# A change to a kernel

A Trainium2 kernel in Tile. Each change is traced through the code before it is run; then its result is given, and at the end why.

## The inputs

From the reference program:

~~~python
D_MODEL = 1024
BATCH = 1
SEQ = 1024
DEPTH = 1
DEC_BATCH = 8
DEC_SEQ = 1
PAST_LEN = 2048
PAGE_SIZE = 128
HEAD_DIM = 64
HEADS_PER_GROUP = 4
DIL_GROUPS = ((128, 1), (512, 4), (2048, 16))
N_HEADS_A = HEADS_PER_GROUP * len(DIL_GROUPS)
D_ATTN = N_HEADS_A * HEAD_DIM
D_GMLP = 512
GMLP_GROUPS = 4
GMLP_GROUP_DIM = D_GMLP // GMLP_GROUPS
CHUNK = 128
D_FF = 2816
N_ADA = 9
EPS = 1e-6
IN_SPLITS = (D_ATTN, 2 * D_ATTN, 3 * D_ATTN, 3 * D_ATTN + D_GMLP, 3 * D_ATTN + 2 * D_GMLP,
             3 * D_ATTN + 2 * D_GMLP + D_MODEL)
D_IN = 3 * D_ATTN + 2 * D_GMLP + 2 * D_MODEL
kernel_name = "hybrid_dilated_attn_gmlp_macaron_decode"
_first_inputs = setup_inputs
_narrow_inputs = setup_inputs
~~~

The reference program's inputs, by name, type and shape:

~~~text
x_prompt: float32 [1, 1024, 1024]
x_sample: float32 [8, 1, 1024]
c_prompt: float32 [1, 1024]
c_sample: float32 [8, 1024]
cache_kv_g0: float32 [1, 8, 128, 2, 4, 64]
cache_kv_g1: float32 [1, 8, 512, 2, 4, 64]
cache_kv_g2: float32 [1, 8, 2048, 2, 4, 64]
ada_w: float32 [1, 1024, 9216]
ada_b: float32 [1, 9216]
norm_g: float32 [1, 3, 1024]
ffn1_up: float32 [1, 1024, 5632]
ffn1_down: float32 [1, 2816, 1024]
w_in: float32 [1, 1024, 5376]
w_branch_a: float32 [1, 768, 1024]
w_branch_b: float32 [1, 512, 1024]
w_out: float32 [1, 1024, 1024]
v_ln_g: float32 [1, 512]
v_ln_b: float32 [1, 512]
w_spatial: float32 [1, 4, 128, 128]
b_spatial: float32 [1, 4, 128]
ffn2_up: float32 [1, 1024, 5632]
ffn2_down: float32 [1, 2816, 1024]
final_g: float32 [1024]
~~~

## The kernel

This version passes the check below. Parts that the changes do not touch are left out, as marked.

~~~python
from collections import deque
from contextlib import ExitStack
import numpy as np
import concourse.bass as bass
from concourse import mybir
from concourse._compat import with_exitstack
FT = mybir.dt.float32
FR = mybir.dt.float32r
AF = mybir.ActivationFunctionType
ALU = mybir.AluOpType
AX = mybir.AxisListType
D = 1024
KD = 8
NP = 1024
NS = 8
NT = NP + NS
DFF = 2816
NF = 22
PARTS = (6, 4, 4, 4, 4)
QW = 258
CW = 344
PW = 516
LS = (128, 512, 2048)
DIL = (1, 4, 16)
EPS = 1e-6
COL = dict(q=0, k=768, v=1536, u=2304, vb=2816, ga=3328, gb=4352)
# ... lines 27 to 35 left out
    same = (i[None, :] // 64) == (i[:, None] // 64)
# ... lines 37 to 45 left out
    def __init__(self, hi, lo, wc):
        self.hi, self.lo, self.wc = hi, lo, wc
    def at(self, k, j):
        o = k * self.wc + j * 128
        return self.hi[:, o:o + 128], self.lo[:, o:o + 128]
@with_exitstack
def trunk(ctx: ExitStack, tc, a, o):
    nc = tc.nc
    P = 128
    PSUM = bass.MemoryType.PSUM
    mm_f = nc.tensor.matmul
    cpool = ctx.enter_context(tc.tile_pool(name="c", bufs=1))
    qp = ctx.enter_context(tc.tile_pool(name="q", bufs=16))
    rawp = ctx.enter_context(tc.tile_pool(name="raw", bufs=2))
    hip = ctx.enter_context(tc.tile_pool(name="hi", bufs=4))
    lop = ctx.enter_context(tc.tile_pool(name="lo", bufs=4))
    tp = ctx.enter_context(tc.tile_pool(name="t", bufs=7))
    sp = ctx.enter_context(tc.tile_pool(name="s", bufs=4))
    dp = ctx.enter_context(tc.tile_pool(name="d", bufs=1, space=bass.MemoryType.DRAM))
    psp = ctx.enter_context(tc.tile_pool(name="ps", bufs=1, space=PSUM))
    ctx.enter_context(tc.manual_schedule())
    uid = [0]
    def nm(s):
        uid[0] += 1
        return f"{s}{uid[0]}"
    def qb(dt=FT, name="qb"):
        return qp.tile([P, 2064], dt, tag="q", name=nm(name))
    def four(t):
        return t.rearrange("p (k t) -> p k t", k=4)
    def rows2(t):
        return t.rearrange("p (k t) -> p k t", k=2)
    def tt(dt=FT):
        return tp.tile([P, PW], dt, tag="t", name=nm("t"))
    def two(t):
        return t[:, :PW].rearrange("p (q t) -> p q t", q=2)
    def ends(t, n=4):
        return t.rearrange("p k (q t) -> p k q t", q=2)[:, :, :, 256:]
    def small(n=8):
        return sp.tile([P, 8], FT, tag="s8", name=nm("s"), bufs=6)[:, :n]
    PSB = psp.tile([P, 8, 512], FT, name="PSB")
    deal = {}
    def dealing(**kw):
        for k, v in kw.items():
            deal[k] = deque(v)
    def bank(use):
        q = deal[use]
        i = q[0]
        q.rotate(-1)
        n = dict(two=2, three=3).get(use)
        return PSB[:, i:i + n, :] if n else PSB[:, i, :]
    def ps_pt():
        return bank("pt")
    def ps_pv():
        return bank("pv")
    def ps_ms():
        return bank("ms")
    def ps_sc():
        return bank("sc")
    START = dict(sc=(4, 6, 5, 5), pt=(7,), ms=(6,), tr=(6, 7), nx=(0, 1, 2, 3))
    UPPER = dict(sc=(6,), pt=(7,), ms=(7,))
    LOWER = dict(two=(4, 0, 2), three=(4, 0), pt=(7,), pv=(6,), ms=(7,))
    MIDDLE = dict(mm=(0, 1, 2), sc=(3, 4), pt=(5,), pv=(6,), ms=(7,))
    PAIRS = dict(two=(0, 2), ms=(7,))
    dealing(**START)
    hi_q, lo_q, smp_q, ada_q = deque(), deque(), deque(), deque()
    pace = [2, 4]
    clock = [0]
    def step(q):
        while q:
            try:
                next(q[0])
                return
            except StopIteration:
                q.popleft()
    beat = [0]
    late = deque()
    def tick():
        beat[0] += 1
        for v in late:
            v[0] -= 1
        while late and late[0][0] <= 0:
            late.popleft()[1]()
        for g in list(hi_q):
            try:
                next(g)
            except StopIteration:
                hi_q.remove(g)
        if beat[0] % pace[0] == 0:
            step(lo_q)
# ... lines 135 to 137 left out
    def drain(q):
        while q:
            step(q)
    copies = deque()
    for g in range(3):
        n = (LS[g] - 1) * 512
        for b in range(NS):
            s = a[f"cache_kv_g{g}"][0, b, 1:].rearrange("r k h d -> (r k h d)")
            t = o[6 + g][0, b, :LS[g] - 1].rearrange("r k h d -> (r k h d)")
            parts = 2 if g == 2 else 1
            rows = 32 if g else 16
            s = s.rearrange("(r c) -> r c", r=rows)
            t = t.rearrange("(r c) -> r c", r=rows)
            for i in range(parts):
                w = rows // parts
                copies.append((t[i * w:(i + 1) * w], s[i * w:(i + 1) * w]))
    def pump_copy():
        if copies:
            t, s = copies.popleft()
            nc.sync.dma_start(t, s)
    slabs, ops = [], []
    def add_slab(src, nk, cols, nw):
        ids = []
        for j in range(nw):
            ids.append(len(ops))
            ops.append((len(slabs), j))
        slabs.append(dict(src=src, nk=nk, cols=cols, nw=nw, left=nw))
        return ids
    st = dict(load=0, free=0, op=0, low=0, done=0, upto=0, last=0)
    raws, born, wts_ = {}, {}, {}
    def stretch():
        marks.append((len(slabs), len(ops)))
    marks = deque()
    def open_stretch():
        st["upto"], st["last"] = marks.popleft()
        fill_loads()
    def fill_loads():
        while st["load"] < min(st["upto"], st["free"] + 2):
            i = st["load"]
            sl = slabs[i]
            raw = rawp.tile([P, 2048], FT, tag="raw", name=nm("raw"))
            nc.sync.dma_start(raw[:, :sl["nk"] * sl["cols"]].rearrange("p (k c) -> p k c", k=sl["nk"]), sl["src"])
            raws[i] = raw
            born[i] = clock[0]
            st["load"] += 1
    def advance():
        i, s = ops[st["op"]]
        sl = slabs[i]
        raw = raws[i]
        nk, cols, nw = sl["nk"], sl["cols"], sl["nw"]
        wc = cols // nw
        n = nk * wc
        hi = hip.tile([P, 1024], FR, tag="hi", name=nm("hi"))
        lo = lop.tile([P, 1024], FR, tag="lo", name=nm("lo"))
        v = raw[:, :nk * cols].rearrange("p (k c) -> p k c", k=nk)[:, :, s * wc:(s + 1) * wc]
        h3 = hi[:, :n].rearrange("p (k c) -> p k c", k=nk)
        l3 = lo[:, :n].rearrange("p (k c) -> p k c", k=nk)
        nc.scalar.activation(h3, v, AF.Copy)
        def low_part():
            nc.vector.tensor_tensor(l3, v, h3.bitcast(FT), op=ALU.subtract)
            st["low"] += 1
            sl["left"] -= 1
            if not sl["left"]:
                del raws[i]
                st["free"] += 1
                fill_loads()
        late.append([2, low_part])
        wts_[st["op"]] = Wt(hi, lo, wc)
        st["op"] += 1
    def pump():
        if st["op"] >= st["last"]:
            return
        i, s = ops[st["op"]]
        if i not in raws or clock[0] - born[i] < 2 or st["op"] - st["done"] >= 4:
            return
        advance()
    def get_wt(i):
        while st["op"] <= i:
            advance()
        while st["low"] <= i:
            late.popleft()[1]()
        return wts_[i]
    def mm_chunk(w, j, K, act, c):
        ps = bank("mm")[:, :c.stop - c.start]
        wt = get_wt(w)
        for k in range(K):
            wh, wl = wt.at(k, j)
            ah, al = act(k, c)
            mm_f(ps, wh, ah, start=(k == 0), stop=False)
            mm_f(ps, wh, al, start=False, stop=False)
            mm_f(ps, wl, ah, start=False, stop=(k == K - 1))
            if k in (2, 5) and k < K - 1:
                tick()
        return ps
    def mm_pair(w, j, K, act, p, qs=(0, 1)):
        ps = bank("two")[:, :, :QW]
        wt = get_wt(w)
        for k in range(K):
            wh, wl = wt.at(k, j)
            ah, al = act(k, p)
            for q in qs:
                h, l = ah[:, q * QW:(q + 1) * QW], al[:, q * QW:(q + 1) * QW]
                mm_f(ps[:, q, :], wh, h, start=(k == 0), stop=False)
                mm_f(ps[:, q, :], wh, l, start=False, stop=False)
                mm_f(ps[:, q, :], wl, h, start=False, stop=(k == K - 1))
            if k < K - 1 and (len(qs) == 2 or k % 2):
                tick()
        return ps
    def mm_thirds(w, j, K, act):
        ps = bank("three")[:, :, :CW]
        wt = get_wt(w)
        for k in range(K):
            wh, wl = wt.at(k, j)
            h, l = act(k)
            for c in range(3):
                cs = slice(c * CW, (c + 1) * CW)
                mm_f(ps[:, c], wh, h[:, cs], start=(k == 0), stop=False)
                mm_f(ps[:, c], wh, l[:, cs], start=False, stop=False)
                mm_f(ps[:, c], wl, h[:, cs], start=False, stop=(k == K - 1))
            if k == K // 2 - 1:
                clock[0] += 1
# ... lines 259 to 264 left out
    def run(jobs):
        for n, (ws, f) in enumerate(jobs):
            f()
            if ws:
                st["done"] += sum(all(w not in m[0] for m in jobs[n + 1:]) for w in ws)
                clock[0] += 1
                pump()
                tick()
    ada_w = a["ada_w"][0].rearrange("(k p) c -> p k c", p=128)
    def ada_load(grp, half):
        t = qb(name="ada")[:, :2048].rearrange("p (k c) -> p k c", k=4)
        nc.sync.dma_start(t, ada_w[:, half * 4:half * 4 + 4, grp * 512:(grp + 1) * 512])
        return t
    ada0, xin, XT = {}, {}, {}
    def load_ada0(grp, *halves):
        for half in halves or (0, 1):
            ada0[grp, half] = ada_load(grp, half)
    def load_x(t):
        if t % 2 == 0:
            xin[t // 2] = rows2(qb(name="xin"))
        nc.sync.dma_start(xin[t // 2][:, t % 2, :1024], a["x_prompt"][0, t * 128:(t + 1) * 128, :])
    cs_rows = rows2(qb(name="cs"))
    crow, srow = cs_rows[:9, 0, :1024], cs_rows[:8, 1, :1024]
    nc.scalar.dma_start(crow[0:1], a["c_prompt"])
    nc.sync.dma_start(crow[1:9], a["c_sample"])
    cst = cpool.tile([P, C_END], FT, name="cst")
    nc.sync.dma_start(cst[:, :C_M0], a["consts"][:, :C_M0])
    ident = cst[:, C_ID:C_ID + 128]
    rows = tt()
    nc.scalar.dma_start(rows[0:72, :128], a["ada_b"].rearrange("l (n p) -> (l n) p", p=128))
    nc.scalar.dma_start(rows[72:96, :128], a["norm_g"].rearrange("l i (n p) -> (l i n) p", p=128))
    nc.scalar.dma_start(rows[96:104, :128], a["final_g"].rearrange("(n p) -> n p", p=128))
    load_ada0(0, 0)
    nc.scalar.dma_start(srow, a["x_sample"].rearrange("b t d -> (b t) d"))
    mis = cpool.tile([P, 24], FT, name="mis")
    R0, ones, nhalf, w00 = mis[:, 0:9], mis[:, 9:10], mis[:, 10:14], mis[:, 14:18]
    nc.vector.memset(ones, 1.0)
    nc.vector.memset(nhalf, -0.5)
    MOD = cpool.tile([P, 72, 9], FT, name="MOD")
    ph = cpool.tile([P, 2048], FT, name="ph")
    RT = ph[:, 512:616]
    STT = cpool.tile([P, 3, 8, 2, 4], FT, name="STT")
    SST = cpool.tile([P, 3, 2, 2], FT, name="SST")
    QSG = [cpool.tile([P, 2, 3, 8], FT, name=f"QSG{i}") for i in range(3)]
    XS = cpool.tile([P, 8, 8], FT, name="XS")
    def rest(n):
        for _ in range(n):
            yield
    scf = ph[:, 256:512].rearrange("p (k t) -> p k t", k=8)
    ada_ps = {}
    def ada_mm(grp, k, w):
        j = k % 4
        mm_f(ada_ps[grp][32 * j:32 * j + 32, :], scf[:, k, :], w, start=(k < 4), stop=(k >= 4))
    def ada_stream():
        todo = [(g, h) for g in range(4, 18) for h in range(2)]
        got = {n: ada_load(*todo[n]) for n in range(2)}
        yield from rest(10)
        for n, (grp, half) in enumerate(todo):
            r = got.pop(n)
            if half == 0:
                ada_ps[grp] = ps_sc()
            for j in range(4):
                ada_mm(grp, half * 4 + j, r[:, j, :])
            if n + 2 < len(todo):
                got[n + 2] = ada_load(*todo[n + 2])
            if half == 1:
                hi_q.append(ada_fin(grp))
            yield from rest(15)
    def ada_fin(grp):
        ps = ada_ps.pop(grp)
        e = tt()
        nc.scalar.activation(e[:, :512], ps, AF.Copy)
        yield
        yield
        yield
        q = ps_pt()
        for b in range(4):
            nc.tensor.transpose(q[:, b * 128:(b + 1) * 128], e[:, b * 128:(b + 1) * 128], ident)
        n0 = grp * 4
        mv = MOD[:, n0:n0 + 4, :]
        qv = q.rearrange("p (b j t) -> p b t j", b=4, j=4)
        nc.vector.tensor_reduce(mv, qv[:, :, :9], axis=AX.X, op=ALU.add)
        nc.vector.tensor_tensor(mv, mv, RT[:, n0:n0 + 4, None].to_broadcast([P, 4, 9]), op=ALU.add)
        m = grp // 2
        if m % 3 == 1:
            g0 = 72 + (m // 3) * 8 + (grp % 2) * 4
            nc.vector.scalar_tensor_tensor(mv, mv, 1.0, RT[:, g0:g0 + 4, None].to_broadcast([P, 4, 9]),
                                           op0=ALU.add, op1=ALU.mult)
        elif m % 3 == 2:
            f = 0.5 if m == 5 else 0.25
            nc.vector.tensor_scalar(mv, mv, f, None, op0=ALU.mult)
    def first_mods(grp):
        ada_ps[grp] = ps_sc()
        for k in range(8):
            ada_mm(grp, k, ada0[grp, k // 4][:, k % 4, :])
            if k % 4 == 3:
                yield
    def silu_c():
        q = ps_ms()
        nc.tensor.transpose(q[:, :104], rows[:104, :128], ident[:104, :104])
        nc.vector.tensor_copy(RT, q[:, :104])
        q = ps_pt()
        for k in range(8):
            nc.tensor.transpose(q[:, k * 16:k * 16 + 9], crow[:, k * 128:(k + 1) * 128], ident[:9, :9])
        nc.vector.memset(ph[:, 256:512], 0.0)
        qv = q[:, :128].rearrange("p (k t) -> p k t", k=8)[:, :, :9]
        th = tt()
        t3 = th[:, :72].rearrange("p (k t) -> p k t", k=8)
        nc.scalar.activation(t3, qv, AF.Tanh, scale=0.5)
        nc.vector.scalar_tensor_tensor(t3, t3, 1.0, qv, op0=ALU.add, op1=ALU.mult)
        nc.vector.tensor_scalar(scf[:, :, :9], t3, 0.5, None, op0=ALU.mult)
    def row_stat(row, w, ss, n):
        for h in range(2):
            e = tt()
            v = row[:, h * 512:(h + 1) * 512]
            if h:
                nc.vector.scalar_tensor_tensor(e[:w, :512], v, 1.0, v, op0=ALU.mult, op1=ALU.mult,
                                               accum_out=ss[:w, 4 + n:5 + n])
            else:
                nc.scalar.activation(e[:w, :512], v, AF.Square, accum_out=ss[:w, n:n + 1])
    def row_rstd(ss, w, i, n):
        r = R0[:w, i:i + n]
        nc.vector.tensor_tensor(r, ss[:w, :n], ss[:w, 4:4 + n], op=ALU.add)
        nc.vector.tensor_scalar(r, r, 1.0 / D, EPS, op0=ALU.mult, op1=ALU.add)
        nc.gpsimd.tensor_tensor(r, r, nhalf[:w, :n], op=ALU.pow)
    BLOCKS = [(0, 128), (128, 128), (QW, 128), (QW + 128, 128), (256, 2), (QW + 256, 2)]
    accp = {}
    def stat_add(row, k, key, place, alone=False):
        if k == 0:
            accp[key] = [place]
            nc.scalar.activation(place, row, AF.Square)
            return
        s = tt()[:, :row.shape[-1]]
        nc.scalar.activation(s, row, AF.Square)
        if alone:
            accp[key].append(s)
        else:
            nc.gpsimd.tensor_tensor(accp[key][0], accp[key][0], s, op=ALU.add)
    def stat_pair(row, k, p):
        stat_add(row, k, p, ph[:, 1024:1540] if p == 0 else ph[:, :PW], k > 5)
    def rstd(key, blks, wait, then):
        parts = accp.pop(key)
        yield from rest(wait)
        ms = ps_ms()
        s, r = small(), small()
        for i, (b, w) in enumerate(blks):
            for n, t in enumerate(parts):
                mm_f(ms[:w, i:i + 1], t[:, b:b + w], ones, start=(n == 0), stop=(n == len(parts) - 1))
        full = sum(w == 128 for b, w in blks)
        for i0, i1, w in ((0, full, 128), (full, len(blks), 2)):
            nc.vector.tensor_scalar(s[:w, i0:i1], ms[:w, i0:i1], 1.0 / D, EPS, op0=ALU.mult, op1=ALU.add)
            nc.gpsimd.tensor_tensor(r[:w, i0:i1], s[:w, i0:i1], nhalf[:w, :i1 - i0], op=ALU.pow)
        yield from rest(then)
        return [r[:w, i:i + 1] for i, (b, w) in enumerate(blks)]
    waiting = set()
    def require(p, s=0):
        while (s, p) in waiting:
            for g in list(hi_q):
                if next(g, 0) == 0:
                    hi_q.remove(g)
    OPS, PLAIN = {}, {}
    def high(t):
        w = qb(FR, "h")
        nc.scalar.activation(four(w[:, :1032]), t, AF.Copy)
        return w
    def low(w, t):
        nc.vector.tensor_tensor(four(w[:, 1032:]), t, four(w[:, :1032]).bitcast(FT), op=ALU.subtract)
    def split_rows(p, slow):
        if not PLAIN:
            PLAIN.update((k, qb(FR, "n").rearrange("p (z t) -> p z t", z=2)) for k in range(8))
        last = None
        for k in range(8):
            t = XT[p][k // 4][:, k % 4]
            hi, lo = (PLAIN[k][:, z, p * PW:(p + 1) * PW] for z in range(2))
            nc.scalar.activation(hi, t, AF.Copy)
            if last:
                nc.vector.tensor_tensor(last[1], last[2], last[0].bitcast(FT), op=ALU.subtract)
            last = hi, lo, t
            if k % 2 or slow:
                yield
        nc.vector.tensor_tensor(last[1], last[2], last[0].bitcast(FT), op=ALU.subtract)
    def quarter(p, h, q):
        return XT[p][h][:, :, q * QW:(q + 1) * QW]
    MORE = {}
    plain_done = [True, True]
    def halves(p, h, gap, pieces=1):
        if h == 0:
            OPS[p] = [None] * 7
        t = quarter(p, h, 0)
        if pieces == 1:
            a = OPS[p][h] = high(t)
            yield from rest(gap)
            low(a, t)
        else:
            a = OPS[p][h] = qb(FR, "h")
            for k in range(0, 4, 2):
                hi, lo = (four(a[:, o_:o_ + 1032])[:, k:k + 2] for o_ in (0, 1032))
                nc.scalar.activation(hi, t[:, k:k + 2], AF.Copy)
                nc.vector.tensor_tensor(lo, t[:, k:k + 2], hi.bitcast(FT), op=ALU.subtract)
                yield
        b = high(quarter(p, h, 1))
        if h:
            OPS[p][6] = b
        else:
            MORE[p] = b
        yield from rest(gap)
        low(b, quarter(p, h, 1))
        waiting.discard((h, p))
    early = [False]
    def blend(p, gap=2):
        while p and (2, 0) in waiting:
            yield
        b11, b12, b21, b22 = (quarter(p, h, q) for h in range(2) for q in range(2))
        H = OPS[p]
        dve = nc.vector.tensor_tensor
        while not early[0] and (1, 1) in waiting:
            yield
        dve(b22, b22, b12, op=ALU.subtract)
        yield from rest(gap)
        dve(b12, b12, b11, op=ALU.subtract)
        while (1, 1) in waiting:
            yield
        H[3] = high(b22)
        yield from rest(gap)
        dve(b11, b11, b22, op=ALU.add)
        yield from rest(gap)
        H[2] = high(b11)
        low(H[3], b22)
        yield from rest(gap)
        low(H[2], b11)
        while p and not plain_done[0]:
            yield
        H[4] = high(b12)
        yield from rest(gap)
        dve(b21, b21, b11, op=ALU.subtract)
        yield from rest(gap)
        low(H[4], b12)
        while p and not plain_done[1]:
            yield
        H[5] = high(b21)
        yield from rest(gap)
        low(H[5], b21)
        waiting.discard((2, p))
    def pair_norm(i, p, b0, blocks, slow):
        x = XT[p]
        rs = yield from rstd(p, BLOCKS, 4 if blocks and p else 5, 2 if p else 3)
        for v, (b, w) in zip(rs, BLOCKS):
            mm_f(PSB[:, b0 + b // QW, b % QW:b % QW + w], v.to_broadcast([w, 128]), ident[:w, :w], start=True, stop=True)
        pb = PSB[:, b0:b0 + 2, :QW]
        sh, gp = 24 * i, 24 * i + 8
# ... lines 515 to 530 left out
    def push_norm(i, p, b0, blocks):
        waiting.add((0, p))
        if blocks and p == 0:
            waiting.update((s, p_) for s in range(3) for p_ in range(2))
        def go():
            yield from pair_norm(i, p, b0, blocks, 1 if p == 0 else 0)
            waiting.discard((0, p))
        hi_q.append(go())
    def keep_x(p, dst):
        for h in range(2):
            nc.sync.dma_start(dst[:, 4 * h:4 * h + 4, p * PW:(p + 1) * PW], XT[p][h])
    class Up:
        ACC = (0, 1, 0, 2, 0, 2, 1)
        AHEAD = 6
        PLAINS = 2
        STEPS = ((0, 0, 0), (1, 0, 1), (0, None, 2), (1, None, 3), (2, 1, 0), (3, 1, 1), (2, 6, 2), (3, 6, 3))
        def __init__(self, w, dst):
            self.w = w[0].rearrange("(k p) c -> p k c", p=128)
            self.dst = dst
            self.turns = [(n, (p,)) for n, p in ((0, 0), (1, 0), (0, 1), (1, 1))]
            self.turns += [(n, (0, 1)) for n in range(self.PLAINS, NF)]
            self.units = [(n, j) for n in range(NF) for j in range(4 if n < self.PLAINS else 7)]
            self.base = {n: self.units.index((n, 0)) for n in range(NF)}
            self.left = [4 if n < self.PLAINS else 1 for n, j in self.units]
            self.n, self.next, self.top, self.gone = len(self.units), 0, 0, [0, 0]
            self.raw, self.wt, self.tmp = {}, {}, {}
        def load(self, n):
            if n < NF:
                r = rawp.tile([P, 2048], FT, tag="raw", name=nm("raw"))
                for h in range(2):
                    nc.sync.dma_start(r[:, h * 1024:(h + 1) * 1024].rearrange("p (k c) -> p k c", k=8),
                                      self.w[:, :, h * DFF + n * 128:h * DFF + (n + 1) * 128])
                self.raw[n] = r
        def take(self, s):
            if s >= self.n:
                return
            n, j = self.units[s]
            a1, a2, b1, b2 = (self.raw[n][:, q * 512:(q + 1) * 512] for q in range(4))
            w = hip.tile([P, 1024], FR, tag="hi", name=nm("hi")) if s % 2 else lop.tile([P, 1024], FR, tag="lo", name=nm("lo"))
            f = nc.vector.tensor_tensor
# ... lines 571 to 575 left out
            if j == 2:
                f(b1, b1, b2, op=ALU.add)
                f(a1, b1, a1, op=ALU.subtract)
            elif j == 3:
                f(a2, a2, a1, op=ALU.subtract)
                f(a1, b2, a1, op=ALU.subtract)
            self.wt[s] = w, src
        def split(self, s):
            w, src = self.wt[s]
            nc.scalar.activation(w[:, :512], src, AF.Copy)
            nc.vector.tensor_tensor(w[:, 512:], src, w[:, :512].bitcast(FT), op=ALU.subtract)
            n, j = self.units[s]
            if s + 1 == self.n or self.units[s + 1][0] > n:
                self.load(n + 2)
        def prepare(self, s):
            while self.next <= min(s, self.n):
                if self.next and self.units[self.next - 1][0] >= self.PLAINS:
                    self.split(self.next - 1)
                self.take(self.next)
                self.next += 1
        def ahead(self, i, j):
            self.top = max(self.top, self.base[i] + j)
            self.prepare(min(self.top + self.AHEAD, self.gone[-2] + 7))
        def used(self, s):
            self.left[s] -= 1
            n = self.gone[-1]
            while n < self.n and not self.left[n]:
                n += 1
            self.gone.append(n)
        def block(self, out, w, h, start, stop):
            go = dict(skip_group_check=True)
            for kk in range(4):
                wh, wl = w[:, kk * 128:(kk + 1) * 128], w[:, 512 + kk * 128:512 + (kk + 1) * 128]
                ah, al = h[:, kk * QW:(kk + 1) * QW], h[:, 1032 + kk * QW:1032 + (kk + 1) * QW]
                mm_f(out, wh, ah, start=(kk == 0 and start), stop=False, **go)
                mm_f(out, wh, al, start=False, stop=False, **go)
                mm_f(out, wl, ah, start=False, stop=(kk == 3 and stop), **go)
                if kk % 2:
                    tick()
        def product(self, i, j, halves_):
            s = self.base[i] + j
            for p in halves_:
                self.block(PSB[:, 2 * self.ACC[j] + p, :QW], self.wt[s][0], OPS[p][j], j in (0, 1, 3, 6), True)
            self.used(s)
        def step(self, i, j, p, first=2):
# ... lines 621 to 632 left out
            else:
                u = self.tmp.pop("u")
                nc.vector.tensor_tensor(u, u, ps, op=ALU.mult)
                d = self.dst[:, i].rearrange("p (s q t) -> p s q t", s=2, q=2)
                nc.gpsimd.dma_start(d[:, p, j // 6, :], u)
        def finish(self, i, j):
# ... lines 639 to 641 left out
            def store(v, q):
                d = self.dst[:, i].rearrange("p (s q t) -> p s q t", s=2, q=2)
                nc.gpsimd.dma_start(d[:, :, q, :], v)
            def gate(v):
                u = new()
                nc.scalar.activation(u, v, AF.Tanh, scale=0.5)
                nc.vector.scalar_tensor_tensor(u, u, 1.0, v, op0=ALU.add, op1=ALU.mult)
                return u
# ... lines 650 to 652 left out
            elif j == 1:
                nc.vector.tensor_tensor(t["a"], t["a"], acc(1), op=ALU.add)
                t["u"] = gate(t.pop("a"))
            elif j == 2:
                t["b"] = new()
# ... lines 658 to 665 left out
            elif j == 5:
                nc.vector.tensor_tensor(t["b"], t["b"], acc(2), op=ALU.add)
                u = t.pop("u")
                nc.vector.tensor_tensor(u, u, t.pop("b"), op=ALU.mult)
                store(u, 0)
            else:
                v = t.pop("d")
                nc.vector.tensor_tensor(v, v, acc(1), op=ALU.add)
                u = gate(v)
                nc.vector.tensor_tensor(u, u, t.pop("c"), op=ALU.mult)
                store(u, 1)
        def run(self, hook, banks, done=0):
            plain_done[:] = False, False
            for n, (i, pairs) in enumerate(self.turns):
                if i >= self.PLAINS:
                    for j in range(7):
                        self.ahead(i, j)
                        if i == self.PLAINS and j == 2:
                            require(0, 2)
                            require(1, 2)
# ... lines 686 to 690 left out
                for j in range(8):
                    if n == 0 and j < done:
                        continue
                    self.ahead(i, self.STEPS[j][0])
# ... lines 695 to 699 left out
    class Down:
        FIRST = [sum(PARTS[:i]) for i in range(len(PARTS))]
        def __init__(self, wd, src, res, gate, samples):
            wd = wd[0].rearrange("(k p) c -> p k c", p=128)
            self.src, self.res, self.gate, self.samples = src, res, gate, samples
            self.raw, self.hl, self.plan = {}, {}, []
            for i0, n in zip(self.FIRST, PARTS):
                if n == 4:
                    s = add_slab(wd[:, i0:i0 + 4, :512], 4, 512, 2) + add_slab(wd[:, i0:i0 + 4, 512:], 4, 512, 2)
                    self.plan.append([(s[m // 2], m % 2) for m in range(8)])
                else:
                    s = sum((add_slab(wd[:, i0:i0 + n, m * 128:m * 128 + 256], n, 256, 2) for m in range(0, 8, 2)), [])
                    self.plan.append([(w, 0) for w in s])
        def load(self, i, ks=(0, 2)):
            if i < len(PARTS):
                raw = self.raw.setdefault(i, {})
                for k in ks:
                    raw[k] = rows2(qb(name="g"))[:, :, :NT]
                    f = self.FIRST[i] + k
                    nc.gpsimd.dma_start(raw[k], self.src[:, f:f + 2, :])
        def split(self, i, wait=0, ks=(0, 2)):
            yield from rest(wait)
            hl = self.hl.setdefault(i, {})
            for k in ks:
                hl[k] = [rows2(qb(FR, "g")) for _ in range(2)]
                for r in range(2):
                    hi, lo = (t[:, r] for t in hl[k])
                    raw = self.raw[i][k][:, r]
                    nc.scalar.activation(hi, raw, AF.Copy)
                    yield
                    nc.vector.tensor_tensor(lo, raw, hi.bitcast(FT), op=ALU.subtract)
                    yield
            if i == 1:
                self.load(2)
        def hook(self, n, j, turns):
            if n == turns - 2 and j == 2:
                self.load(0)
            if n < turns - 1:
                return
            if j in (1, 2):
# ... lines 740 to 744 left out
                if j == 2:
                    for _ in self.first:
                        pass
                    self.load(0, (4,))
            elif j == 3:
                for p in range(2):
                    XT[p] = [four(qb(name="x")) for h in range(2)]
                for h in range(2):
                    for p in range(2):
                        src, x = self.res[:, 4 * h:4 * h + 4, p * PW:(p + 1) * PW], XT[p][h]
                        if self.samples is None:
                            nc.gpsimd.dma_start(x, src)
# ... lines 757 to 765 left out
            elif j == 5:
                self.load(1)
                advance()
        def job(self, i, m, p, qs, then):
            w, j = self.plan[i][m]
            act = lambda k, p: tuple(t[:, k % 2, p * PW:(p + 1) * PW] for t in self.hl[i][k // 2 * 2])
            def f():
                ps = mm_pair(w, j, PARTS[i], act, p, qs)[:, qs[0]:qs[-1] + 1]
                x = two(XT[p][m // 4][:, m % 4])[:, qs[0]:qs[-1] + 1]
                g = self.gate + m
                nc.vector.scalar_tensor_tensor(x[:, :, :256], ps[:, :, :256], MOD[:, g, 0:1], x[:, :, :256],
                                               op0=ALU.mult, op1=ALU.add)
                n = len(qs)
                s = small(2 * n).rearrange("p (q t) -> p q t", q=n)
                c = 1 + 4 * p + 2 * qs[0]
# ... lines 781 to 785 left out
        PIECES = ((0, 0, 256, 0, 0), (0, 258, 86, 0, 258), (1, 0, 170, 0, 344), (1, 172, 172, 1, 0), (2, 0, 84, 1, 172),
                  (2, 86, 256, 1, 258))
        ENDS = ((0, 256), (1, 170), (2, 84), (2, 342))
# ... lines 789 to 821 left out
    g_d = dp.tile([P, NF, NT], FT, name="g_d")
    xs_d = dp.tile([P, 8, NT], FT, name="xs_d")
    x2_d = dp.tile([P, 8, NT], FT, name="x2_d")
    up1, down1 = Up(a["ffn1_up"], g_d), Down(a["ffn1_down"], g_d, xs_d, 16, XS)
    win = a["w_in"][0].rearrange("(k p) c -> p k c", p=128)
    def in_slab(col, n=1):
        return add_slab(win[:, :, col:col + 128 * n], 8, 128 * n, n)
# ... lines 829 to 856 left out
    for grp in (1, 3):
# ... lines 858 to 862 left out
    SXT, XN = {}, {}
    def raw_x(t):
        row = xin[t // 2][:, t % 2, :1024]
        c0 = PW * (t // 4) + BLOCKS[t % 4][0]
        for h in range(2):
            q = bank("tr")
            for k in range(4):
                nc.tensor.transpose(q[:, k * 128:(k + 1) * 128], row[:, (h * 4 + k) * 128:(h * 4 + k + 1) * 128], ident)
            e = tt()[:, :512]
            nc.scalar.activation(e, q, AF.Copy)
            nc.gpsimd.dma_start(xs_d[:, 4 * h:4 * h + 4, c0:c0 + 128], e.rearrange("p (k t) -> p k t", k=4))
    def row_scale(t):
        ss = small()
        row_stat(xin[t // 2][:, t % 2, :1024], 128, ss, 0)
        row_rstd(ss, 128, t, 1)
    def over_rms(t, h):
        if h == 0 and t % 2 == 0:
            XN[t // 2] = rows2(qb(name="xn"))
        src, dst = (v[t // 2][:, t % 2, h * 512:(h + 1) * 512] for v in (xin, XN))
        r = R0[:, t:t + 1]
        if t % 2 == h:
            nc.scalar.activation(dst, src, AF.Copy, scale=r)
        else:
            nc.vector.tensor_scalar(dst, src, r, None, op0=ALU.mult)
    def turned_x(t, h, qs, ks=range(4)):
        for k in ks:
            f = h * 4 + k
            nc.tensor.transpose(qs[k][:, t % 4 * 128:(t % 4 + 1) * 128], XN[t // 2][:, t % 2, f * 128:(f + 1) * 128], ident)
# ... lines 891 to 907 left out
    def sample_norm(h):
        v = SXT[0][:, 4 * h:4 * h + 4]
        nc.vector.tensor_tensor(v, v, MOD[:, 8 + 4 * h:12 + 4 * h, 1:9], op=ALU.mult)
        for p in range(2):
            c = 4 * p
            nc.vector.tensor_tensor(ends(XT[p][h]), v[:, :, c:c + 4].rearrange("p k (q t) -> p k q t", q=2),
                                    MOD[:, 4 * h:4 * h + 4, 1 + c:5 + c].rearrange("p k (q t) -> p k q t", q=2), op=ALU.add)
    def modulate(p, k, q):
        out = two(XT[p][k // 4][:, k % 4])[:, :, :256]
        src = q.rearrange("p (q t) -> p q t", q=2)
        if k % 2:
            nc.vector.tensor_scalar(out, src, MOD[:, 8 + k, 0:1], MOD[:, k, 0:1], op0=ALU.mult, op1=ALU.add)
        else:
            nc.scalar.activation(out, src, AF.Identity, bias=MOD[:, k, 0:1], scale=MOD[:, 8 + k, 0:1])
    def steps(g, n=99):
        for _ in range(n):
            if next(g, 0) == 0:
                return
# ... lines 926 to 940 left out
    got = [bank("nx") for k in range(4)]
# ... lines 942 to 970 left out
    got = [PSB[:, i, :] for i in (4, 6, 5, 7)]
# ... lines 972 to 1012 left out
    def hook1(n, j):
        if n == len(up1.turns) - 2 and j == 0:
            drain(ada_q)
            while hi_q:
                tick()
            nc.vector.tensor_copy(R0[:, :8], RT[:, 96:104])
        down1.hook(n, j, len(up1.turns))
        if n >= 8 and j == 2:
            pump_copy()
    up1.run(hook1, (2, 2, 4, 6), 4)
    def last1(m, p, qs):
        stat_pair(XT[p][m // 4][:, m % 4], m, p)
        if m == 7:
            keep_x(p, xs_d)
            push_norm(1, p, 6, False)
    down1.run(last1, [(0, (0, 1)), (1, (0, 1))])
    dealing(**MIDDLE)
    sg_d = dp.tile([P, 8, NT], FT, name="sg_d")
    sb_d = dp.tile([P, 8, NT], FT, name="sb_d")
    tb_d = dp.tile([P, 8, NT], FT, name="tb_d")
    def plain(k, cs):
        return PLAIN[k][:, 0, cs], PLAIN[k][:, 1, cs]
    def in_jobs(ws, evac, outer=False):
        def job(i, c):
            def f():
                require(c // 2)
                evac(i, c, mm_chunk(ws[i], 0, 8, plain, slice(c * QW, (c + 1) * QW)))
            return [ws[i]], f
        n = range(len(ws))
        if outer:
            return [job(i, 2 * p + q) for p in range(2) for i in n for q in range(2)]
        return [job(i, c) for i in n for c in range(4)]
    def third_jobs(ws, evac, outer=False):
        def job(i, c):
            cs = slice(c * CW, (c + 1) * CW)
            return [ws[i]], lambda: evac(i, c, cs, mm_chunk(ws[i], 0, 8, plain, cs))
        n = range(len(ws))
        return [job(i, c) for c in range(3) for i in n] if outer else [job(i, c) for i in n for c in range(3)]
    def gate_out(m0, dst):
        def evac(i, c, cs, ps):
            t = tt()[:, :CW]
            nc.scalar.activation(t, ps, AF.Tanh, scale=0.5)
            nc.gpsimd.dma_start(dst[:, m0 + i, cs], t)
        return evac
    QK, AT = {}, []
    QB = ph[:, :512].rearrange("p (j b c) -> p j b c", j=2, b=8)
    def perm(v, g, c0, c1):
        d = DIL[g]
        if d == 1:
            return v[:, c0:c1]
        return v.rearrange("p (r a) -> p a r", r=d)[:, c0 // d:c1 // d, :]
# ... lines 1064 to 1082 left out
    def has_prev(g, i):
        return i > 0 if g == 0 else (i % 2 == 1 if g == 1 else False)
    def kv_rows(g, kv, j, src):
        cs = slice(j * 128, (j + 1) * 128)
        out = o[2 + g][0, 0].rearrange("t k h d -> t k (h d)")[:, kv, cs]
        if g == 0:
            nc.gpsimd.dma_start(out, src)
        elif g == 1:
            nc.gpsimd.dma_start(out.rearrange("(q r) c -> q r c", r=4), src)
    def kv_rows2(kv, j, src, v0, nv):
        cs = slice(j * 128, (j + 1) * 128)
        out = o[4][0, 0].rearrange("t k h d -> t k (h d)")[:, kv, cs].rearrange("(i r) c -> i r c", r=16)
        for rr in range(2):
            nc.gpsimd.dma_start(out[:, 2 * v0 + rr:2 * (v0 + nv):2, :], src[rr * 64:(rr + 1) * 64])
    def attend(g, j):
# ... lines 1098 to 1100 left out
        VT = QK["t"][:, j, :1024].rearrange("p (b c) -> p b c", b=8)
# ... lines 1102 to 1130 left out
        def score(n):
# ... lines 1132 to 1134 left out
            for h in range(2):
                S = ps_sc()
# ... lines 1137 to 1210 left out
    CSS = {}
    def cache_load(g, hf):
        CSS[g, hf] = CS = qb(name="cs")[:, :2048].rearrange("p (b c) -> p b c", b=4)
        src = a[f"cache_kv_g{g}"][0, hf * 4:hf * 4 + 4].rearrange("b l k h d -> b l (k h d)")
        nc.gpsimd.dma_start(CS, src[:, 0::DIL[g], :].rearrange("b l c -> l b c"))
    def sample(g):
        QS = QSG[g]
# ... lines 1218 to 1224 left out
        for hf in range(2):
            b0 = hf * 4
            kts = []
            CS = CSS[g, hf]
# ... lines 1229 to 1240 left out
            S = ps_ms()
# ... lines 1242 to 1293 left out
        def evac(i, c, ps):
            evs[i](0, c, ps)
# ... lines 1296 to 1304 left out
    def bcast(src, n):
        return bass.AP(tensor=src.tensor, offset=src.offset, ap=[[0, 128], [1, n]])
    MZ = []
# ... lines 1308 to 1383 left out
    PA = 2, 2
# ... lines 1385 to 1390 left out
    V = [four(qb(name="vb")) for _ in range(2)]
    U = [four(qb(name="u")) for _ in range(2)]
    v_done, u_done = [0], [0]
    def ln_rows(q, w, dst):
        st6 = small(8)
        mv = small(8)
        nc.vector.bn_stats(st6[:w, :6], q[:w, :])
        nc.vector.bn_aggr(mv[:w, :2], st6[:w, :6])
        nc.vector.tensor_scalar(mv[:w, 2:3], mv[:w, 1:2], EPS, None, op0=ALU.add)
        nc.gpsimd.tensor_tensor(mv[:w, 3:4], mv[:w, 2:3], nhalf[:w, :1], op=ALU.pow)
        f4 = lambda x: x.rearrange("p (f c) -> p f c", f=4)
        nc.vector.tensor_scalar(dst, f4(q[:w, :]), mv[:w, 0:1], mv[:w, 3:4], op0=ALU.subtract, op1=ALU.mult)
        nc.vector.tensor_tensor(dst, dst, f4(vlg[:w]), op=ALU.mult)
        nc.vector.tensor_tensor(dst, dst, f4(vlb[:w]), op=ALU.add)
    def block(rows_, t):
        b = BLOCKS[t % 4][0]
        return rows_[t // 4][:, :, b:b + 128]
# ... lines 1408 to 1471 left out
    def copy_to(dst, flag):
        def evac(i, c, cs, ps):
            for p in range(2):
                c0, c1 = max(cs.start, p * PW), min(cs.stop, (p + 1) * PW)
                if c0 < c1:
                    nc.scalar.activation(dst[p][:, i, c0 - p * PW:c1 - p * PW], ps[:, c0 - cs.start:c1 - cs.start], AF.Copy)
            if i == 3:
                flag[0] = (2, 5, 8)[c]
        return evac
# ... lines 1481 to 1483 left out
    GM, AS = {}, {}
    def split_g(p):
        GM[p] = [four(qb(FR, "gm")) for _ in range(2)]
        hi, lo = GM[p]
        for k in range(0, 4, 2):
            src = U[p][:, k:k + 2]
            nc.scalar.activation(hi[:, k:k + 2], src, AF.Copy)
            nc.vector.tensor_tensor(lo[:, k:k + 2], src, hi[:, k:k + 2].bitcast(FT), op=ALU.subtract)
            yield
# ... lines 1493 to 1505 left out
    def now(g, *args):
        return [([], lambda: hi_q.append(g(*args)))]
    ld = {}
    def fetch(key, d, m, p):
        ld[key] = [tt() for _ in d]
        for t, s in zip(ld[key], d):
            nc.gpsimd.dma_start(t, s[:, m, p * PW:(p + 1) * PW])
    mp = [(m, p) for n in range(0, 8, 2) for p in range(2) for m in (n, n + 1)]
    def fetch_bb(n):
        if n < 16:
            fetch(("b", n), [sb_d], *mp[n])
    def fetch_ba(n):
        if n < 16:
            fetch(("a", n), [sg_d, tb_d], n // 2, n % 2)
# ... lines 1520 to 1523 left out
        def f():
            fetch_bb(n + 2)
            if n == 15:
                fetch_ba(0)
            pb = mm_pair(wb, j, 4, act_g, p)
            t, = ld.pop(("b", n))
            nc.vector.scalar_tensor_tensor(two(t), two(t), 1.0, pb, op0=ALU.add, op1=ALU.mult)
            nc.sync.dma_start(tb_d[:, m, p * PW:(p + 1) * PW], t)
# ... lines 1532 to 1544 left out
    M = {}
    def merged(k, p):
        return tuple(four(t)[:, k % 4] for t in M[p, k // 4])
    def ba_job(n):
        m, p = divmod(n, 2)
        def f():
            fetch_ba(n + 1)
            ps = mm_pair(p_ba[m], 0, 6, act_a, p)
            x1, x2 = ld.pop(("a", n))
            nc.vector.scalar_tensor_tensor(two(x1), two(x1), 1.0, ps, op0=ALU.add, op1=ALU.mult)
            nc.vector.tensor_tensor(x1, x1, x2, op=ALU.add)
            if m % 4 == 0:
                M[p, m // 4] = qb(FR, "m"), qb(FR, "m")
            hi, lo = merged(m, p)
            nc.scalar.activation(hi, x1, AF.Copy)
            nc.vector.tensor_tensor(lo, x1, hi.bitcast(FT), op=ALU.subtract)
# ... lines 1561 to 1564 left out
    def xold(n):
        if n < 16:
            p, m = pm[n]
            xl[n] = tt()
            nc.gpsimd.dma_start(xl[n], xs_d[:, m, p * PW:(p + 1) * PW])
# ... lines 1570 to 1601 left out
    def hook2(n, j):
        if n == 5 and j == 0:
            nc.gpsimd.dma_start(fgb, bcast(a["final_g"], 1024))
        down2.hook(n, j, len(up2.turns))
        if n >= 4 and j == 2:
            pump_copy()
    up2.run(hook2, (2, 4, 6, 4))
    SPOT = {(0, 0): (1024, 1540), (1, 0): (1540, 1798), (1, 1): (1024, 1282)}
    def last2(m, p, qs):
        key = p, qs[0]
        last = key == (1, 1)
        c0, c1 = qs[0] * QW, (qs[-1] + 1) * QW
        x = XT[p][m // 4][:, m % 4, c0:c1]
        stat_add(x, m, key, ph[:, slice(*SPOT[key])], last and m == 7)
        if last and m < 4:
            nc.scalar.activation(x, x, AF.Copy, scale=fgc[:, m:m + 1])
        if m == 7:
            hi_q.append(finish_last() if last else finish(p, qs))
    def turned(p, b, w, hf, q):
        for k in range(4):
            nc.tensor.transpose(q[:w, k * 128:(k + 1) * 128], XT[p][hf][:, k, b:b + w], ident)
        return q
    def scaled(row, w, hf, q, r):
        f4 = lambda v: v.rearrange("p (f c) -> p f c", f=4)
        nc.vector.scalar_tensor_tensor(f4(row[:w, hf * 512:(hf + 1) * 512]), f4(q[:w, :]), r,
                                       f4(fgb[:w, hf * 512:(hf + 1) * 512]), op0=ALU.mult, op1=ALU.mult)
    def out_rows(p, b, w):
        q, t = divmod(b, QW)
        if w == 128:
            r = 512 * p + 256 * q + t
            return o[0][0, r:r + 128, :]
        return o[1].rearrange("b t d -> (b t) d")[4 * p + 2 * q:4 * p + 2 * q + 2]
    def shifted(blks, q0):
        return [(b - q0 * QW, w) for b, w in blks]
    def finish(p, qs):
        blks = [v for v in BLOCKS if v[0] // QW in qs]
        rs = yield from rstd((p, qs[0]), shifted(blks, qs[0]), 5, 3)
        for (b, w), r in zip(blks, rs):
            row = rows2(qb(name="y"))[:, 0, :1024]
            for hf in range(2):
                scaled(row, w, hf, turned(p, b, w, hf, ps_pt() if hf else ps_pv()), r)
                yield
            nc.sync.dma_start(out_rows(p, b, w), row[:w])
# ... lines 1645 to 1668 left out
_INS = ['x_prompt', 'x_sample', 'c_prompt', 'c_sample', 'cache_kv_g0', 'cache_kv_g1', 'cache_kv_g2', 'ada_w', 'ada_b',
        'norm_g', 'ffn1_up', 'ffn1_down', 'w_in', 'w_branch_a', 'w_branch_b', 'w_out', 'v_ln_g', 'v_ln_b', 'w_spatial',
        'b_spatial', 'ffn2_up', 'ffn2_down', 'final_g']
_OUTS = [(1, 1024, 1024), (8, 1, 1024), (1, 1, 128, 2, 4, 64), (1, 1, 512, 2, 4, 64), (1, 1, 1024, 2, 4, 64),
         (1, 1, 128, 512), (1, 8, 128, 2, 4, 64), (1, 8, 512, 2, 4, 64), (1, 8, 2048, 2, 4, 64), (1, 8, 1, 512)]
def build(shapes):
    import concourse.bacc as _bacc
    import concourse.tile as _tile
    nc = _bacc.Bacc("TRN2", target_bir_lowering=False, num_devices=1)
    a = {n: nc.dram_tensor(f"in_{n}_dram", s, FT, kind="ExternalInput").ap() for n, s in shapes.items()}
    o = [nc.dram_tensor(f"out_{i}_dram", s, FT, kind="ExternalOutput").ap() for i, s in enumerate(_OUTS)]
    with _tile.TileContext(nc) as tc:
        trunk(tc, a, o)
    return nc
def kernel(**inputs):
    from concourse.bass_utils import run_bass_kernel_spmd as _run
    arrays = {n: np.ascontiguousarray(inputs[n]) for n in _INS}
    arrays["consts"] = const_block()
    nc = build({n: v.shape for n, v in arrays.items()})
    r = _run(nc, [{f"in_{n}_dram": v for n, v in arrays.items()}], core_ids=[0])
    return tuple(r.results[0][f"out_{i}_dram"] for i in range(len(_OUTS)))
~~~

## The check

Each version is built for the chip and then run in the instruction-level simulator with its race detector on. The run must end, and the outputs must be finite and agree with the reference within bounds. A version can fail by a data race, a semaphore race, a deadlock, NaN or inf, wrong values, a read of memory that it has not written, or a refusal by the build. The simulator fills memory that was never written with NaN and refuses most reads of bytes that still belong to an earlier tile. Tile gives a tile its slot at its first write; tiles of one tag take their slots in the order in which the code first writes them, while other ready work may be reordered; a deadlock over slots is found when the kernel is built.

## Change 1, to the kernel above

~~~diff
--- before.py
+++ after.py
@@ -316,21 +316,41 @@
         j = k % 4
         mm_f(ada_ps[grp][32 * j:32 * j + 32, :], scf[:, k, :], w, start=(k < 4), stop=(k >= 4))
     def ada_stream():
-        todo = [(g, h) for g in range(4, 18) for h in range(2)]
-        got = {n: ada_load(*todo[n]) for n in range(2)}
-        yield from rest(10)
-        for n, (grp, half) in enumerate(todo):
-            r = got.pop(n)
-            if half == 0:
+        c3 = qb(FR, "sc")[:, :256].rearrange("p (k t) -> p k t", k=8)
+        f3 = ph[:, 256:512].rearrange("p (k t) -> p k t", k=8)
+        nc.scalar.activation(c3, f3, AF.Copy)
+        nc.vector.tensor_tensor(f3[:, :, 16:25], f3[:, :, :9], c3[:, :, :9].bitcast(FT), op=ALU.subtract)
+        nc.scalar.activation(c3[:, :, 16:25], f3[:, :, 16:25], AF.Copy)
+        todo = [(g, c, h) for g in range(4, 18) for c in range(2) for h in range(2)]
+        raw = qb(name="ada")[:, :2048].rearrange("p (n k c) -> p n k c", n=2, k=4)
+        hl = qb(FR, "ada")[:, :2048].rearrange("p (n k c) -> p n k c", n=2, k=4)
+        def load(n):
+            if n < len(todo):
+                g, c, h = todo[n]
+                c0 = g * 512 + c * 256
+                nc.sync.dma_start(raw[:, n % 2], ada_w[:, h * 4:h * 4 + 4, c0:c0 + 256])
+        load(0)
+        load(1)
+        yield from rest(9)
+        for n, (grp, c, half) in enumerate(todo):
+            r = raw[:, n % 2]
+            nc.scalar.activation(hl[:, 0], r, AF.Copy)
+            yield
+            yield
+            nc.vector.tensor_tensor(hl[:, 1], r, hl[:, 0].bitcast(FT), op=ALU.subtract)
+            load(n + 2)
+            yield from rest(3)
+            if c == 0 and half == 0:
                 ada_ps[grp] = ps_sc()
-            for j in range(4):
-                ada_mm(grp, half * 4 + j, r[:, j, :])
-            if n + 2 < len(todo):
-                got[n + 2] = ada_load(*todo[n + 2])
-            if half == 1:
-                hi_q.append(ada_fin(grp))
-            yield from rest(15)
-    def ada_fin(grp):
+            for z in range(2):
+                for j in range(4):
+                    mm_f(ada_ps[grp][32 * j:32 * j + 32, c * 256:c * 256 + 256], c3[:, half * 4 + j, :], hl[:, z, j, :],
+                         start=(half == 0 and z == 0), stop=(half == 1 and z == 1))
+            if c == 1 and half == 1:
+                hi_q.append(ada_fin(grp, True))
+            yield
+            yield
+    def ada_fin(grp, parts=False):
         ps = ada_ps.pop(grp)
         e = tt()
         nc.scalar.activation(e[:, :512], ps, AF.Copy)
@@ -342,7 +362,7 @@
             nc.tensor.transpose(q[:, b * 128:(b + 1) * 128], e[:, b * 128:(b + 1) * 128], ident)
         n0 = grp * 4
         mv = MOD[:, n0:n0 + 4, :]
-        qv = q.rearrange("p (b j t) -> p b t j", b=4, j=4)
+        qv = q.rearrange("p (b j t) -> p b t j", b=4, t=16 if parts else 32)
         nc.vector.tensor_reduce(mv, qv[:, :, :9], axis=AX.X, op=ALU.add)
         nc.vector.tensor_tensor(mv, mv, RT[:, n0:n0 + 4, None].to_broadcast([P, 4, 9]), op=ALU.add)
         m = grp // 2
~~~

### Trace

1. The diff, in order.
 - `ada_stream` start: `c3`, a `qb(FR)` tile (tag `q`, columns 0:256), gets rounded `f3` (`ph[:, 256:512]`). Residuals go to `f3[:, :, 16:25]`, then to `c3[:, :, 16:25]`.
 - Loads: `todo` goes from 28 to 56 entries. One `raw` and one `hl` tile (both tag `q`, 2048 columns) replace the rotating `ada_load` tiles.
 - Body: split to hi/lo, then 8 float32r matmuls per trip into quadrants 32j, columns `c*256:+256`, of the `ps_sc` bank.
 - `ada_fin(grp, parts)`: the final reduction view uses t=16 or t=32.

2. Arithmetic of the stationary operand. The old `scf` has 8 blocks of 32 columns, data in 0:9, zeros elsewhere from `nc.vector.memset(ph[:, 256:512], 0.0)`. The first activation fills all 256 columns of `c3`, so 9:16 and 25:32 hold zeros. Columns 16:25 hold the low part. Output rows of quadrant j are 0:9 for high, 16:25 for low. With t=16, 512 = 4·8·16, so j becomes 8 and `qv[:, :, :9]` sums 4 quadrants × (high, low). The sum is correct. With t=32, j is 4, as before.

3. Does writing `f3[:, :, 16:25]` spoil `first_mods`, which reads `scf`? It would only fill rows 16:25 of each quadrant for groups 0 to 3, and `ada_fin(grp)` with t=32 reads rows 0:9. Harmless in either order.

4. Accumulation flags. Trip n=0 (grp 4, c=0, half 0): z=0 starts in quadrants 0..3, z=1 accumulates. n=1 (half 1): z=1, stop. n=2 (c=1) starts again in the same bank and quadrants. The Trainium skill's PSUM page says a first matmul clears bits over the whole bank in the written quadrants, but not data. The c=0 columns are finished by then and receive no further matmul, so they survive. Last trip n=55 ends grp 17 the same way.

5. `raw` double buffering. Trip n reads `raw[:, n % 2]` by activation and subtract, then `load(n + 2)` refills that half: a WAR inside one tile, which Tile tracks. `hl` is rewritten in trip n+1 after the matmuls of trip n: tracked too. `load` at n=54, 55 asks for 56, 57 and the guard `if n < len(todo)` stops it. No race here.

6. Bank life. `ada_fin` is appended at the end of a group, and its first step copies the bank on the next tick. The next group's first matmul is at least 7 stream steps later. Under `UPPER` sc is bank 6 only, while `Up.ACC` covers banks 0 to 5. In order.

7. Float32r into partitions 32, 64, 96: is it legal? The PSUM page remarks that float32r matmuls force col_grp=0xf, while these outputs are 32-partition column tiles. Whether the builder refuses that is not stated, and no printed line decides it. It stays a possible refusal.

8. Slots of tag `q`: `qp` has `bufs=16`. The old stream kept two `ada` tiles in flight and each died after one trip. The new one keeps `c3`, `raw` and `hl`, all used by the matmuls of every trip up to n=55. So 3 slots are held from start to end of the stream, with no turnover.

9. What else holds `q` slots during `up1.run`? `OPS[p] = [None] * 7`: entries 0, 1 and 6 come from `halves` and 2 to 5 from `blend`, each by `qb(FR, "h")`. That is 7 per p, 14 for both. `product` reads `OPS[p][j]` for j 0..6, and `self.turns += [(n, (0, 1)) for n in range(self.PLAINS, NF)]` repeats that through the last turn. None of the 14 dies before then.
 Old steady sum: 14 + 2 = 16, exactly the pool. This agrees with `hook1`, which drains `ada_q` at turn `len - 2`, j == 0, before `down1.hook` loads two `g` tiles at j == 2.
 New steady sum: 14 + 3 = 17 against 16.

10. Could the stream end before all 14 exist? It needs 9 + 56·7 = 401 steps (the old one 10 + 28·15 = 430). The lines of `tick` that step `ada_q` are left out. `block` ticks twice, so the four plain turns give about 4·8·2 = 64 ticks, and each later turn 7·2·2 = 28. All operands must exist by `if i == self.PLAINS and j == 2`, with `require(0, 2)` and `require(1, 2)`: roughly 70 ticks in. At about a step a tick the stream is near trip 8 of 56. The drain before the end of `up1` also shows it is meant to last through those turns.

11. Could a transient excess be tolerated? While `H[5] = high(b21)` is made, `XT[1][1]` is alive too, so the passing code momentarily asks for 14 + 1 + 2 = 17. There an `ada` tile is released by each trip's matmuls, and the next `ada_load` can take the slot `XT[1][1]` leaves. Turnover closes that case.
 In the new code nothing turns over. The tile that comes last among the 17 waits for one of:
 - an `OPS` tile, freed after the last Up turn;
 - `c3`, `raw` or `hl`, freed after trip 55.

12. Follow the wait. If the last one is `OPS[1][5]`, its activation waits for a slot. PE cannot get past `product(2, 5, (0, 1))`, which reads it. The whole kernel is under `tc.manual_schedule()`, which makes each engine issue its instructions in the order written, so the matmuls of later trips stand behind that product and trip 55 is never reached. `c3`, `raw` and `hl` are never released. If instead `hl` were the late one, its activation waits and the stream's matmuls block PE before the products that would free `OPS`. Either order closes a cycle.

13. Weighing. Arithmetic, flags, reuse and banks hold. The float32r column tile is an open, possible refusal. The slot count is a certain shortage: 17 long-lived tiles against 16, with releases standing behind their own waiters. The forecast is a deadlock over tag `q`, found when the kernel is built.

Verdict before the run: it deadlocks (chance of passing: 7 in 100).

### Result

The version deadlocked.

~~~text
DeadlockException: Deadlock detected!
Tile ada117_1098 (needed by I-1170, InstActivation from kernel.py::337) is waiting for a slot of tag 'q' of pool 'q' (bufs=16); all of that tag's slots are held by ada116_1097, h101_896, h103_929, h106_970, h107_997, h109_1016, h114_1078, h43_287, h51_415, h52_420, h74_594, h76_644, h78_656, h96_846, h98_874, sc115_1093.
If the tiles on a line above must be live at the same time, raise bufs= for their tag or give some of them another tag.
  line 1707, in kernel: nc = build({n: v.shape for n, v in arrays.items()})
  line 1700, in build: with _tile.TileContext(nc) as tc:
~~~

## Trying a fix

Steps 8, 9 and 12 found it. The holders are fourteen `h` tiles, `sc115_1093` (`c3`) and `ada116_1097` (`raw`); `ada117_1098` is `hl`, the seventeenth against `bufs=16`. `c3` needs only 256 columns, so it can take a tag `t` tile.

~~~diff
--- before.py
+++ after.py
@@ -317,5 +317,5 @@
         mm_f(ada_ps[grp][32 * j:32 * j + 32, :], scf[:, k, :], w, start=(k < 4), stop=(k >= 4))
     def ada_stream():
-        c3 = qb(FR, "sc")[:, :256].rearrange("p (k t) -> p k t", k=8)
+        c3 = tt(FR)[:, :256].rearrange("p (k t) -> p k t", k=8)
         f3 = ph[:, 256:512].rearrange("p (k t) -> p k t", k=8)
         nc.scalar.activation(c3, f3, AF.Copy)
~~~

Tag `q` falls to 14 + 2 = 16, the old steady sum, and no SBUF is added. Tag `t` keeps 6 of 7 slots for turnover. The printed parts of `finish` suggest about four live tiles and `ada_fin` adds one, so it likely fits, though left-out lines could add more. Step 7's float32r column tiles were hidden by the deadlock and remain the larger risk, as a refusal or wrong values. Chance of passing: 66 in 100.

The patched version was refused by the build.

~~~text
DOES NOT COMPILE: (Matmult: I-1218)Source Kernel "build:"File "kernel.py",line 347 [INTERNAL_ERROR] [NCC_IXCG864] ISA check failed
 6# 0x00005624DD45959B in bin/walrus_driver
[cut]
~~~

### A second try, on top of the first

The run shows the slot fault is gone and the refusal it hid, step 7's open point, appears. `Matmult: I-1218` at line 347 fails `ISA check failed`; the rest is cut. The stream's matmul joins float32r operands to a 32-column output at partition `32 * j`, where the old `ada_mm` used float32. The Trainium skill's PSUM page says float32r forces the full column group, which likely contradicts such an output. The message does not say which `j` failed, so a 32-column output at partition 0 is unproven too. A repair must keep float32r and use the 128-column form of `mm_chunk`. Eight products then accumulate in one group: a window starting at block k puts k's rows at 0:32. Block 7 reads to 7·32 + 128 = 352, so columns 256:512 need finite values. `ada_fin` must sum only two 16-column groups.

~~~diff
--- before.py
+++ after.py
@@ -317,7 +317,9 @@
         mm_f(ada_ps[grp][32 * j:32 * j + 32, :], scf[:, k, :], w, start=(k < 4), stop=(k >= 4))
     def ada_stream():
-        c3 = tt(FR)[:, :256].rearrange("p (k t) -> p k t", k=8)
+        cw = tt(FR)
+        c3 = cw[:, :256].rearrange("p (k t) -> p k t", k=8)
         f3 = ph[:, 256:512].rearrange("p (k t) -> p k t", k=8)
         nc.scalar.activation(c3, f3, AF.Copy)
+        nc.scalar.activation(cw[:, 256:512], ph[:, 256:512], AF.Copy)
         nc.vector.tensor_tensor(f3[:, :, 16:25], f3[:, :, :9], c3[:, :, :9].bitcast(FT), op=ALU.subtract)
         nc.scalar.activation(c3[:, :, 16:25], f3[:, :, 16:25], AF.Copy)
@@ -345,6 +347,7 @@
             for z in range(2):
                 for j in range(4):
-                    mm_f(ada_ps[grp][32 * j:32 * j + 32, c * 256:c * 256 + 256], c3[:, half * 4 + j, :], hl[:, z, j, :],
-                         start=(half == 0 and z == 0), stop=(half == 1 and z == 1))
+                    k0 = 32 * (half * 4 + j)
+                    mm_f(ada_ps[grp][:, c * 256:c * 256 + 256], cw[:, k0:k0 + 128], hl[:, z, j, :],
+                         start=(half == 0 and z == 0 and j == 0), stop=(half == 1 and z == 1 and j == 3))
             if c == 1 and half == 1:
                 hi_q.append(ada_fin(grp, True))
@@ -363,5 +366,5 @@
         n0 = grp * 4
         mv = MOD[:, n0:n0 + 4, :]
-        qv = q.rearrange("p (b j t) -> p b t j", b=4, t=16 if parts else 32)
+        qv = q.rearrange("p (b j t) -> p b t j", b=4, t=16 if parts else 32)[:, :, :, :2 if parts else 4]
         nc.vector.tensor_reduce(mv, qv[:, :, :9], axis=AX.X, op=ALU.add)
         nc.vector.tensor_tensor(mv, mv, RT[:, n0:n0 + 4, None].to_broadcast([P, 4, 9]), op=ALU.add)
~~~

Every stream matmul now has 128 stationary and 256 moving columns with output from partition 0, a shape close to the passing float32r ones. Rows 0:9 and 16:25 hold the high and low sums over all eight blocks; the other rows are finite and unused. Two groups share a bank but run one after the other. The remaining risks are the sliced reduction view and an unseen fault behind the refusal; both look modest. Chance of passing: 83 in 100.

The patched version passed the check.

The run confirms that tag `t` has room for `cw` and that 128-column float32r outputs from partition 0 are accepted; it does not isolate what the refusal objected to, and the patched version was not run on a chip. The patch cures both faults. It gives up the four separate column tiles. "A repair must" is too strong: the 128-column form passed, and no other form was tried. "Eight products" is sixteen: eight blocks times hi and lo. "columns 256:512 need finite values": 256:352 suffices. The tag `t` forecast guessed at left-out lines.

## Why change 1 failed

Tile gives a tile its slot at its first write; if none of the tag's slots is free, that write waits for a release. The message shows tag `q` full when `hl` needs one. Before the change, each `ada_load` tile was released after its own trip's matmuls, so the stream held two slots beside the 14 operands.

The runs showed a second fault behind the deadlock. The build refused the stream's float32r matmul with a 32-column stationary operand and an output at `32 * j`. It accepted the same operands' data with 128 stationary columns and the output starting at partition 0. The old `ada_mm` has the same 32-column outputs at `32 * j` with float32 operands, and the build accepts it. The page's remark that float32r forces the full column group fits this, but no run tried 32 columns at partition 0 alone.

On a chip. The build stops while the instructions are being ordered, so no program exists and nothing reaches a chip.

The trace in hindsight. The forecast was right. Steps 8, 9 and 12 decided it, with the second branch of step 12 (`hl` late) being what happened.

Step 8, "all used by the matmuls of every trip": the matmuls read `c3` and `hl` only; `raw` is held by the activation, the subtract and the reloads.

Step 10, "the stream is near trip 8 of 56" when all operands exist: all 14 `h` names precede `sc115_1093`, so the stream had not begun. This rested on left-out lines.

Step 11, "14 + 1 + 2 = 17" while `H[5]` is made: for the same reason no `ada` tile of the stream existed then, which leaves 14 + 1 = 15.

Step 7's doubt proved real: once the slots sufficed, the build refused that matmul.

To carry over. When rotating tiles of a shared tag are replaced by tiles held across a whole loop, add them to every other tile of that tag live at the same time and compare with `bufs`. Then check whether every holder's release stands behind the waiter or its own consumers. When a matmul's dtype changes, check its output shape and start partition against what the new dtype allows: a deadlock found first can hide that refusal.
